# A change to a kernel

A Trainium2 kernel in Tile for eight cores. Each change is traced through the code before it is run; then its result is given, and at the end why.

## The inputs

From the reference program:

~~~python
D_MODEL = 1024
BATCH = 1
SEQ = 2048
DEPTH = 1
CHUNK = 64
D_MIX = D_MODEL
D_LRU = D_MIX // 2
D_ATTN = D_MIX - D_LRU
HEAD_DIM = 64
N_ATTN_HEADS = D_ATTN // HEAD_DIM
LRU_BLOCKS = 8
LRU_BLOCK_W = D_LRU // LRU_BLOCKS
CONV_W = 4
LRU_C = 8.0
Q_BLOCK = 128
N_IN = 2 * D_LRU + 4 * D_ATTN + N_ATTN_HEADS
DEEPNORM_ALPHA = (2.0 * DEPTH) ** 0.25
DEEPNORM_BETA = (8.0 * DEPTH) ** -0.25
LN_EPS = 1e-5
NEG_INF = -1e30
kernel_name = "hymba_rglru_fox_adaln_deepnorm"
_first_inputs = setup_float32
_narrow_inputs = setup_float32
~~~

The reference program's inputs, by name, type and shape, before any split over the cores:

~~~text
x: bfloat16 [1, 2048, 1024]
c: bfloat16 [1, 1024]
w_ada: bfloat16 [1, 1024, 3072]
b_ada: bfloat16 [1, 3072]
w_in: bfloat16 [1, 1024, 3080]
b_fgate: bfloat16 [1, 8]
conv_w: bfloat16 [1, 4, 512]
conv_b: bfloat16 [1, 512]
w_gate_a: bfloat16 [1, 8, 64, 64]
b_gate_a: bfloat16 [1, 512]
w_gate_x: bfloat16 [1, 8, 64, 64]
b_gate_x: bfloat16 [1, 512]
lru_lambda: bfloat16 [1, 512]
norm_lru: bfloat16 [1, 512]
norm_attn: bfloat16 [1, 512]
w_out: bfloat16 [1, 1024, 1024]
ln_gain: bfloat16 [1, 1024]
ln_bias: bfloat16 [1, 1024]
~~~

## The kernel

This version passes the check below.

~~~python
import contextlib
import math
from concourse import mybir, bass
from concourse.libnrt import PhysicalAddress, get_dma_mask_from_physical, logical_to_physical_core_id
AF = mybir.ActivationFunctionType
OP = mybir.AluOpType
AX = mybir.AxisListType
ET = mybir.EngineType
ALL = ("core_a", "core_b", "hbm")
NEG = -1e30
ALPHA = 2.0 ** 0.25
EPS = 1e-5
def input_shard_spec():
    return {
        "x": (None, ALL, None),
        "w_ada": (None, None, ALL),
        "b_ada": (None, ALL),
        "conv_w": (None, None, ALL),
        "conv_b": (None, ALL),
        "w_gate_a": (None, ALL, None, None),
        "b_gate_a": (None, ALL),
        "w_gate_x": (None, ALL, None, None),
        "b_gate_x": (None, ALL),
        "lru_lambda": (None, ALL),
        "norm_lru": (None, ALL),
        "norm_attn": (None, ALL),
    }
def kernel(tc, ins, outs):
    nc = tc.nc
    bf = mybir.dt.bfloat16
    f32 = mybir.dt.float32
    out = outs[0]
    G = [list(range(8))]
    V, S, P, T = nc.vector, nc.scalar, nc.gpsimd, nc.tensor
    with (
        tc.sbuf_pool(name="big", bufs=1) as big,
        tc.sbuf_pool(name="work", bufs=2) as work,
        tc.psum_pool(name="ps", bufs=2) as ps,
    ):
        every = [big.tile([128, 8, 8, 64], bf, name=f"every{j}") for j in range(4)]
        modall = big.tile([128, 8, 3], f32, name="modall")
        lfc = big.tile([128, 8, 2], f32, name="lfc")
        rml = big.tile([128, 8, 66], f32, name="rml")
        rma = [big.tile([64, 8, 128], bf, name=f"rma{t}") for t in range(2)]
        rsa = [big.tile([128, 8, 1], f32, name=f"rsa{t}") for t in range(2)]
        gath = [big.tile([128, 8, 1024], bf, name=f"gath{t}") for t in range(2)]
        def build(cc, order):
            s_ev, s_mod, s_lf, s_l, s_a, s_s, s_g = (
                cc.sems[0:4], cc.sems[4], cc.sems[5], cc.sems[6], cc.sems[7:9], cc.sems[9:11], cc.sems[11:19])
            def bcast(dst, src, sem, **kw):
                inc = cc.remote_dma_broadcast_einops(dst, src, remote_sem=sem, **kw)
                cc.wait_inc(sem, inc, acquire=[dst])
            S.preload_act_table_set("silu_and_others")
            cst = big.tile([8, 128], bf, name="cst")
            nc.sync.dma_start(out=cst[:], in_=ins["c"][0].rearrange("(k p) -> k p", k=8))
            xt = [big.tile([128, 1024], bf, name=f"xt{t}") for t in range(2)]
            nc.sync.dma_start(out=xt[0][:], in_=ins["x"][0, 0:128, :])
            wada = work.tile([128, 8, 384], bf, name="wada", tag="E", bufs=1)
            nc.sync.dma_start(out=wada[:], in_=ins["w_ada"][0].rearrange("(k p) n -> p k n", k=8))
            badas = big.tile([1, 384], bf, name="badas")
            nc.sync.dma_start(out=badas[:], in_=ins["b_ada"][:, :])
            nc.sync.dma_start(out=xt[1][:], in_=ins["x"][0, 128:256, :])
            pid = nc.sync.partition_id()
            wr = [big.tile([128, 8, 2, 64], bf, name=f"wr{m}") for m in range(3)]
            def load_w(m):
                for g in range(2):
                    src = ins["w_in"][0, :, bass.ds(pid * 64 + 512 * (2 * m + g), 64)]
                    nc.sync.dma_start(out=wr[m][:, :, g, :], in_=src.rearrange("(k p) f -> p k f", k=8))
            load_w(1)
            load_w(0)
            ident = big.tile([128, 128], bf, name="ident")
            P.memset(ident[:], 0.0)
            P.affine_select(out=ident[:], in_=ident[:], compare_op=OP.not_equal, fill=1.0, base=0,
                            pattern=[[-1, 128]], channel_multiplier=1)
            mhalf = big.tile([128, 8], f32, name="mhalf")
            P.memset(mhalf[:], -0.5)
            warm = big.tile([128, 512], bf, name="warm")
            V.memset(warm[:], 0.5)
            onesb = big.tile([128, 128], bf, name="onesb")
            V.memset(onesb[:], 1.0)
            onesf = big.tile([128, 128], f32, name="onesf")
            V.memset(onesf[:], 1.0)
            tiny = big.tile([128, 1], f32, name="tiny")
            V.memset(tiny[:], 1e-37)
            lnh = big.tile([128, 1], f32, name="lnh")
            V.memset(lnh[:], math.log(0.5))
            eps = big.tile([128, 1], f32, name="eps")
            V.memset(eps[:], EPS)
            zerob = big.tile([128, 128], bf, name="zerob")
            V.memset(zerob[:], 0.0)
            bones = big.tile([128, 2], bf, name="bones")
            V.memset(bones[:], 0.0)
            V.memset(bones[0:64, 0:1], 1.0)
            V.memset(bones[64:128, 1:2], 1.0)
            mones = big.tile([3, 128], bf, name="mones")
            V.memset(mones[:], -1.0)
            identf = big.tile([128, 128], f32, name="identf")
            P.tensor_copy(identf[:], ident[:])
            wf = big.tile([128, 8, 8], bf, name="wf")
            def keep_warm(n):
                pw = ps.tile([128, 2, 512], f32, name="pw", tag="w")
                for i in range(n):
                    T.matmul(pw[:, i % 2, :], onesb[:], warm[:], start=True, stop=True)
            cact = work.tile([8, 128], bf, name="cact")
            S.activation(cact[:], cst[:], AF.Silu)
            pc = ps.tile([128, 512], f32, name="pc", tag="pv")
            T.transpose(pc[:, 0:4].bitcast(bf), cact[:], ident[0:8, 0:8])
            cT = big.tile([128, 8], bf, name="cT")
            V.tensor_copy(cT[:], pc[:, 0:4].bitcast(bf))
            keep_warm(2)
            rs_, ag_ = [], []
            def ln_stats(t):
                st = work.tile([128, 2, 6], f32, name="st")
                for hh in range(2):
                    V.bn_stats(st[:, hh, :], xt[t][:, 512 * hh:512 * hh + 512])
                ag = work.tile([128, 2], f32, name="ag")
                V.bn_aggr(ag[:], st[:].rearrange("p a b -> p (a b)"))
                ve = work.tile([128, 1], f32, name="ve")
                V.tensor_scalar(ve[:], ag[:, 1:2], EPS, None, OP.add)
                rs = work.tile([128, 1], f32, name="rs")
                P.tensor_tensor(rs[:], ve[:], mhalf[:, 0:1], OP.pow)
                rs_.append(rs)
                ag_.append(ag)
            mine = [big.tile([128, 2, 8, 64], bf, name=f"mine{t}") for t in range(2)]
            def ln_apply(t):
                return ln_flip(ln_norm(t))
            def ln_norm(t):
                xh = work.tile([128, 1024], bf, name="xh", tag="xh", bufs=3)
                V.tensor_scalar(xh[:], xt[t][:], ag_[t][:, 0:1], rs_[t][:], OP.subtract, OP.mult)
                return xh
            def ln_flip(xh):
                pTs = []
                for kh in range(2):
                    pT = ps.tile([128, 2, 512], f32, name="pT", tag="w")[:, 0, :]
                    pTb = pT[:, 0:256].bitcast(bf).rearrange("p (k t) -> p k t", k=4)
                    for k in range(4):
                        kt = 4 * kh + k
                        T.transpose(pTb[:, k, :], xh[:, 128 * kt:128 * kt + 128], ident[:])
                    pTs.append(pTb.rearrange("p k (j t) -> p j k t", j=2))
                return pTs
            def ln_evac(t, pTs):
                V.tensor_copy(mine[t][:, :, 0:4, :], pTs[0])
                S.copy(mine[t][:, :, 4:8, :], pTs[1])
            def gather(t):
                for j in range(2):
                    bcast(every[2 * t + j][:], mine[t][:, j], s_ev[2 * t + j], repeat="R p k t -> S p R k t")
            ln_stats(0)
            pT0 = ln_apply(0)
            pm = ps.tile([128, 512], f32, name="pm", tag="pv")
            for i in range(3):
                for k in range(8):
                    T.matmul(pm[:, i:i + 1], wada[:, k, 128 * i:128 * i + 128], cT[:, k:k + 1],
                             start=(k == 0), stop=False)
                T.matmul(pm[:, i:i + 1], badas[:, 128 * i:128 * i + 128], onesb[0:1, 0:1],
                         start=False, stop=True)
            modc = big.tile([128, 3], f32, name="modc")
            V.tensor_copy(modc[:], pm[:, 0:3])
            keep_warm(8)
            bcast(modall[:], modc[:], s_mod, repeat="R p f -> S p R f")
            mod = modall[:].rearrange("p r i -> p (r i)")
            ln_evac(0, pT0)
            gather(0)
            P.memset(wf[:, 0, 0:1], 0.0)
            P.memset(wr[2][:, 0, 0, 0:1], 0.0)
            nc.sync.dma_start(out=wf[:], in_=ins["w_in"][0, :, 3072:3080].rearrange("(k p) f -> p k f", k=8))
            load_w(2)
            ln_stats(1)
            scl = big.tile([128, 8], f32, name="scl")
            V.tensor_scalar(scl[:], mod[:, 8:16], 1.0, None, OP.add)
            shb = big.tile([128, 8], bf, name="shb")
            V.tensor_copy(shb[:], mod[:, 0:8])
            wm = [big.tile([128, 8, 128], bf, name=f"wm{m}") for m in range(3)]
            bcol = big.tile([128, 3], f32, name="bcol")
            def modulate(m):
                for k in range(8):
                    V.tensor_scalar(wm[m][:, k, :], wr[m][:, k].rearrange("p g f -> p (g f)"), scl[:, k:k + 1], None,
                                    OP.mult)
            def wbias(m):
                pb = ps.tile([128, 512], f32, name="pb", tag="pv")
                for k in range(8):
                    T.matmul(pb[:, 0:1], wr[m][:, k].rearrange("p g f -> p (g f)"),
                             shb[:, k:k + 1], start=(k == 0), stop=(k == 7))
                V.tensor_copy(bcol[:, m:m + 1], pb[:, 0:1])
            qa = big.tile([128, 2048], bf, name="qa")
            ka = big.tile([128, 2048], bf, name="ka")
            xrB = big.tile([128, 1027], bf, name="xrB")
            sz = big.tile([128, 1024], bf, name="sz")
            vza = big.tile([128, 2048], bf, name="vza")
            def tok(ap, j):
                return ap.rearrange("p (r j t) -> p r j t", j=4, t=64)[:, :, j, :]
            def inproj_steps(j, m):
                pj = ps.tile([128, 512], f32, name="pj", **(dict(tag="s") if m < 2 else dict(tag="pv")))
                for k in range(8):
                    T.matmul(pj[:], wm[m][:, k, :], every[j][:, :, k, :], start=(k == 0), stop=(k == 7))
                    if k % 2 and k < 7:
                        yield
                pv3 = pj[:].rearrange("p (r t) -> p r t", r=8)
                if m == 0:
                    for h in range(2):
                        sl = slice(64 * h, 64 * h + 64)
                        V.tensor_scalar(tok(xrB[sl, 3:1027], j), pv3[0:64, 4 * h:4 * h + 4, :], bcol[0:64, 0:1], None,
                                        OP.add)
                    for h in range(2):
                        sl = slice(64 * h, 64 * h + 64)
                        S.activation(tok(sz[sl, :], j), pv3[64:128, 4 * h:4 * h + 4, :], AF.Silu,
                                     bias=bcol[64:128, 0:1])
                elif m == 1:
                    V.tensor_scalar(tok(qa[0:64, :], j), pv3[0:64], bcol[0:64, 1:2], 0.125, OP.add, OP.mult)
                    V.tensor_scalar(tok(ka[0:64, :], j), pv3[64:128], bcol[64:128, 1:2], None, OP.add)
                else:
                    S.activation(tok(vza[0:64, :], j), pv3[0:64], AF.Identity, bias=bcol[0:64, 2:3])
                    S.activation(tok(vza[64:128, :], j), pv3[64:128], AF.Silu, bias=bcol[64:128, 2:3])
            def inproj(j, m):
                for _ in inproj_steps(j, m):
                    pass
            modulate(1)
            wbias(1)
            xh1 = ln_norm(1)
            first = inproj_steps(0, 1)
            for _ in range(3):
                next(first)
            pT1 = ln_flip(xh1)
            ln_evac(1, pT1)
            next(first, None)
            gather(1)
            modulate(0)
            wbias(0)
            inproj(1, 1)
            triU = big.tile([128, 128], f32, name="triU")
            P.affine_select(out=triU[:], in_=onesf[:], compare_op=OP.is_ge, fill=0.0, base=0,
                            pattern=[[1, 128]], channel_multiplier=-1)
            maskqk = big.tile([128, 128], bf, name="maskqk")
            P.affine_select(out=maskqk[:], in_=zerob[:], compare_op=OP.is_ge, fill=NEG, base=0,
                            pattern=[[-1, 128]], channel_multiplier=1)
            maskkq = big.tile([128, 128], bf, name="maskkq")
            P.affine_select(out=maskkq[:], in_=zerob[:], compare_op=OP.is_ge, fill=NEG, base=0,
                            pattern=[[1, 128]], channel_multiplier=-1)
            wga = big.tile([128, 128], bf, name="wga")
            wgx = big.tile([128, 128], bf, name="wgx")
            P.memset(wga[:], 0.0)
            P.memset(wgx[:], 0.0)
            P.memset(qa[64:128, :], 0.0)
            P.memset(ka[64:128, :], 1.0)
            P.memset(xrB[0:64, 0:3], 0.0)
            bfg = big.tile([128, 8], bf, name="bfg")
            nc.sync.dma_start(out=bfg[:], in_=ins["b_fgate"][0].partition_broadcast(128))
            prow = big.tile([10, 2, 64], bf, name="prow")
            nc.sync.dma_start(out=prow[0:4, 0, :], in_=ins["conv_w"][0])
            for i, n in enumerate(["conv_b", "b_gate_a", "b_gate_x", "lru_lambda", "norm_lru", "norm_attn"]):
                nc.sync.dma_start(out=prow[4 + i:5 + i, 0, :], in_=ins[n][:, :])
            for h in range(2):
                sl = slice(64 * h, 64 * h + 64)
                nc.sync.dma_start(out=wga[sl, sl], in_=ins["w_gate_a"][0, 0])
                nc.sync.dma_start(out=wgx[sl, sl], in_=ins["w_gate_x"][0, 0])
            nc.sync.dma_start(out=qa[64:67, :], in_=mones[:].unsqueeze(1).to_broadcast([3, 16, 128]))
            P.tensor_copy(prow[:, 1, :], prow[:, 0, :])
            wfm = big.tile([128, 8, 8], bf, name="wfm")
            V.tensor_tensor(wfm[:], wf[:], scl[:].unsqueeze(2).to_broadcast([128, 8, 8]), OP.mult)
            inproj(0, 0)
            lfo = big.tile([128, 8, 2], f32, name="lfo")
            pf = ps.tile([128, 512], f32, name="pf", tag="pv")
            for k in range(8):
                T.matmul(pf[:, 16:24], shb[:, k:k + 1].to_broadcast([128, 128]), wf[:, k, :],
                         start=(k == 0), stop=(k == 7), skip_group_check=True)
            for t in range(2):
                for j in range(2):
                    for k in range(8):
                        T.matmul(pf[64 * j:64 * j + 64, 8 * t:8 * t + 8], mine[t][:, j, k, :], wfm[:, k, :],
                                 start=(k == 0), stop=(k == 7), skip_group_check=True)
            fz = work.tile([128, 2, 8], f32, name="fz")
            bff = work.tile([128, 8], f32, name="bff")
            V.tensor_tensor(bff[:], pf[:, 16:24], bfg[:], OP.add)
            V.tensor_tensor(fz[:], pf[:, 0:16].rearrange("p (t h) -> p t h", t=2),
                            bff[:].unsqueeze(1).to_broadcast([128, 2, 8]), OP.add)
            fab = work.tile([128, 2, 8], f32, name="fab")
            V.scalar_tensor_tensor(fab[:], fz[:], -1.0, fz[:], OP.mult, OP.max)
            S.preload_act_table_set("natural_log_exp_and_others")
            S.activation(fab[:], fab[:], AF.Exp, scale=-1.0)
            S.activation(fab[:], fab[:], AF.Ln, bias=1.0)
            V.scalar_tensor_tensor(lfo[:].rearrange("p h t -> p t h"), fz[:], 0.0, fab[:], OP.min, OP.subtract)
            bcast(lfc[:], lfo[:], s_lf, rearrange="R p S t -> S p R t")
            inproj(2, 1)
            pp = ps.tile([128, 512], f32, name="pp", tag="pv")
            T.transpose(pp[:, 0:5].bitcast(bf), prow[:].rearrange("r h c -> r (h c)"), ident[0:10, 0:10])
            pcol = big.tile([128, 10], f32, name="pcol")
            V.tensor_copy(pcol[:], pp[:, 0:5].bitcast(bf))
            cw, cb, lam = pcol[:, 0:4], pcol[:, 4:5], pcol[:, 7:8]
            sp = big.tile([128, 8], f32, name="sp")
            V.scalar_tensor_tensor(sp[:, 0:1], lam, -1.0, lam, OP.mult, OP.max)
            V.tensor_scalar(sp[:, 3:4], lam, -1.0, 0.0, OP.mult, OP.max)
            S.activation(sp[:, 1:2], sp[:, 0:1], AF.Exp, scale=-1.0)
            S.activation(sp[:, 2:3], sp[:, 1:2], AF.Ln, bias=1.0)
            S.preload_act_table_set("silu_and_others")
            inproj(1, 0)
            V.tensor_tensor(sp[:, 4:5], sp[:, 3:4], sp[:, 2:3], OP.add)
            sp4 = big.tile([128, 4], f32, name="sp4")
            V.tensor_scalar(sp4[:, 0:1], sp[:, 4:5], 4.0, None, OP.mult)
            V.tensor_scalar(sp4[:, 1:2], sp[:, 4:5], -4.0, None, OP.mult)
            V.tensor_scalar(sp4[:, 2:3], sp[:, 4:5], -8.0, None, OP.mult)
            hb = big.tile([128, 2], f32, name="hb")
            V.tensor_scalar(hb[:], pcol[:, 5:7], 0.5, None, OP.mult)
            dg = big.tile([128, 4, 128], bf, name="dg")
            for k in range(4):
                V.tensor_scalar(dg[:, k, :], ident[:], cw[:, k:k + 1], None, OP.mult)
            lf2 = lfc[:].rearrange("p r t -> p (r t)")
            cs = work.tile([128, 16], f32, name="cs")
            V.tensor_tensor_scan(cs[:], onesf[:, 0:16], lf2, 0.0, OP.mult, OP.add)
            cx = work.tile([128, 16], f32, name="cx")
            V.tensor_tensor(cx[:], cs[:], lf2, OP.subtract)
            inproj(3, 1)
            pd = ps.tile([128, 512], f32, name="pd", tag="pv")
            T.matmul(pd[:, 0:16], triU[:], lf2, start=True, stop=False)
            T.matmul(pd[:, 0:16], onesf[:], cx[:], start=False, stop=True)
            dd = work.tile([128, 16], f32, name="dd")
            V.tensor_copy(dd[:], pd[:, 0:16])
            d3 = work.tile([128, 3, 16], bf, name="d3")
            V.tensor_copy(d3[:, 0, :], dd[:])
            V.tensor_tensor(dd[:], dd[:], d3[:, 0, :], OP.subtract)
            V.tensor_copy(d3[:, 1, :], dd[:])
            V.tensor_tensor(dd[:], dd[:], d3[:, 1, :], OP.subtract)
            V.tensor_copy(d3[:, 2, :], dd[:])
            inproj(2, 0)
            modulate(2)
            wbias(2)
            pdt = ps.tile([128, 512], f32, name="pdt", tag="pv")
            pdb = pdt[0:48, 0:64].bitcast(bf)
            T.transpose(pdb, d3[:].rearrange("p s c -> p (s c)"), ident[:])
            drow = work.tile([48, 128], bf, name="drow")
            V.tensor_copy(drow[:], pdb)
            for s in range(3):
                nc.sync.dma_start(out=ka[64 + s:65 + s, :], in_=drow[16 * s:16 * s + 16, :])
                nc.sync.dma_start(out=qa[67 + s:68 + s, :], in_=drow[16 * s:16 * s + 16, :])
            inproj(3, 0)
            V.tensor_copy(xrB[64:128, 0:3], xrB[0:64, 1024:1027])
            va = big.tile([128, 16, 128], bf, name="va")
            P.memset(va[:, :, 0:64], 1.0)
            xa = [big.tile([128, 1024], f32, name=f"xa{t}") for t in range(2)]
            for t in range(2):
                P.tensor_scalar(xa[t][:], xt[t][:], ALPHA, None, OP.mult)
            wo = big.tile([128, 8, 1024], bf, name="wo")
            wov = ins["w_out"][0].rearrange("(k p) n -> p k n", k=8)
            nc.sync.dma_start(out=wo[:, 0:4], in_=wov[:, 0:4])
            nc.sync.dma_start(out=wo[:, 4:8], in_=wov[:, 4:8])
            gainb = big.tile([128, 1024], bf, name="gainb")
            biasb = big.tile([128, 1024], bf, name="biasb")
            nc.sync.dma_start(out=gainb[:], in_=ins["ln_gain"][0].partition_broadcast(128))
            nc.sync.dma_start(out=biasb[:], in_=ins["ln_bias"][0].partition_broadcast(128))
            pgt = ps.tile([128, 2, 512], f32, name="pgt", tag="w")
            for k in range(8):
                T.matmul(pgt[:, k // 4, 128 * (k % 4):128 * (k % 4) + 128],
                         mod[:, 16 + k:17 + k].to_broadcast([128, 128]), identf[:], start=True, stop=True)
            gateb = work.tile([128, 1024], bf, name="gateb", bufs=1)
            S.copy(gateb[:], pgt[:].rearrange("p a b -> p (a b)"))
            xc = big.tile([128, 1024], bf, name="xc")
            pcv = ps.tile([128, 2, 512], f32, name="pcv", tag="w")
            for n in range(2):
                for k in range(4):
                    T.matmul(pcv[:, n, :], dg[:, k, :], xrB[:, 512 * n + k:512 * n + k + 512],
                             start=(k == 0), stop=(k == 3))
            S.activation(xc[:], pcv[:].rearrange("p a b -> p (a b)"), AF.Identity, bias=cb)
            msl = big.tile([128, 8, 66], f32, name="msl")
            mslb = msl[:].bitcast(bf)
            msa = [big.tile([128, 8, 128], bf, name=f"msa{t}") for t in range(2)]
            qsa = [big.tile([128, 8, 1], f32, name=f"qsa{t}") for t in range(2)]
            ysq = work.tile([128, 2048], bf, name="ysq", tag="E", bufs=1)
            def sel(ap, t, g, lo):
                return ap.rearrange("p (s t i) -> p s t i", t=2, i=128)[:, 4 * g + lo:4 * g + 4, t, :]
            def rowmax(t, g):
                nm = work.tile([128, 4], bf, name="nm")
                for i in range(4):
                    qt = 8 * g + 2 * i + t
                    nk = 128 * (qt + 1)
                    nch = (nk + 511) // 512
                    nmt = work.tile([128, 4], f32, name="nmt")
                    for ch in range(nch):
                        w = min(512, nk - 512 * ch)
                        sp_ = ps.tile([128, 512], f32, name="s1", tag="s")
                        last = ch == nch - 1
                        T.matmul(sp_[:, 0:w], qa[:, 128 * qt:128 * qt + 128], ka[:, 512 * ch:512 * ch + w],
                                 start=True, stop=not last)
                        if last:
                            T.matmul(sp_[:, w - 128:w], ident[:], maskqk[:], start=False, stop=True)
                        V.tensor_reduce(nmt[:, ch:ch + 1], sp_[:, 0:w], axis=AX.X, op=OP.max, negate=True)
                        if last:
                            V.tensor_reduce(nm[:, i:i + 1], nmt[:, 0:nch], axis=AX.X, op=OP.min)
                        yield
                pmr = ps.tile([128, 512], f32, name="pmr", tag="s")
                for i in range(4):
                    T.matmul(pmr[96:97, 128 * i:128 * i + 128], nm[:, i:i + 1], ident[:], start=True, stop=True)
                S.copy(sel(qa[96:97, :], t, g, 0), pmr[96:97, :].rearrange("p (s i) -> p s i", s=4))
            def key_pairs(t, g):
                kmax = 8 * g + 6 + t
                kt = 0
                while kt <= kmax:
                    lo = max(0, (kt - t - 8 * g + 1) // 2)
                    pair = [kt]
                    if kt + 1 <= kmax and max(0, (kt + 2 - t - 8 * g) // 2) == lo:
                        pair.append(kt + 1)
                    yield t, g, pair, lo, kmax
                    kt += len(pair)
            def scores(t, g, pair, lo, kmax):
                n = 128 * (4 - lo)
                st2 = ps.tile([128, 2, 512], f32, name="st2", tag="w")
                for a, k in enumerate(pair):
                    diag = k >= 8 * g + t and (k - t) % 2 == 0
                    T.matmul(st2[:, a, 0:n], ka[:, 128 * k:128 * k + 128], sel(qa[:], t, g, lo),
                             start=True, stop=not diag)
                    if diag:
                        T.matmul(st2[:, a, 0:128], ident[:], maskkq[:], start=False, stop=True)
                pt = work.tile([128, 2, 512], bf, name="pt", bufs=4)
                S.activation(pt[:, 0:len(pair), 0:n], st2[:, 0:len(pair), 0:n], AF.Exp)
                return pt
            pvas = {}
            def values(t, g, pair, lo, kmax, pt):
                n = 128 * (4 - lo)
                if pair[0] == 0:
                    pvas[t, g] = ps.tile([128, 512], f32, name="pva", tag="pv")
                pva = pvas[t, g]
                for a, k in enumerate(pair):
                    T.matmul(pva[:, 512 - n:512], va[:, k, :], pt[:, a, 0:n], start=(k == 0), stop=(k == kmax),
                             skip_group_check=True)
                return pair[-1] == kmax
            def epilogue(t, g):
                pva = pvas[t, g]
                final = (t, g) == (1, 1)
                rc = work.tile([128, 512], f32, name="rc", bufs=1)
                S.activation(rc[64:128, :], pva[0:64, :], AF.Ln)
                S.activation(rc[64:128, :], rc[64:128, :], AF.Exp, scale=-1.0)
                ya = work.tile([128, 512], bf, name="ya")
                V.tensor_tensor(ya[64:128, :], pva[64:128, :], rc[64:128, :], OP.mult)
                yv = ya[64:128, :].rearrange("p (s i) -> p s i", s=4)
                if final:
                    S.activation(sel(ysq[64:128, :], t, g, 0), yv, AF.Square)
                else:
                    V.tensor_tensor(sel(ysq[64:128, :], t, g, 0), yv, yv, OP.mult)
                V.tensor_tensor(msa[t][64:128, 4 * g:4 * g + 4, :], yv, sel(vza[64:128, :], t, g, 0), OP.mult)
            def steps(f, n):
                for _ in range(n):
                    next(f, None)
            def rest(f):
                for _ in f:
                    pass
            def sumsq(dst, lo, ts, tag="s"):
                pss = ps.tile([128, 512], f32, name="pss", tag=tag)
                for c, t in enumerate(ts):
                    for s in range(8):
                        T.matmul(pss[:, 8 * c + s:8 * c + s + 1],
                                 ysq[lo:lo + 64, 256 * s + 128 * t:256 * s + 128 * t + 128],
                                 onesb[lo:lo + 64, 0:1], start=True, stop=True)
                V.tensor_copy(dst, pss[:, 0:8 * len(ts)].rearrange("p (c s) -> p s c", s=8))
            def exchange_lru():
                sumsq(msl[:, :, 64:66], 0, (0, 1))
                bcast(rml[:], msl[:], s_l, rearrange="R p S f -> S p R f")
            def exchange(t):
                bcast(rma[t][:], msa[t][64:128], s_a[t], rearrange="R p S f -> S p R f")
                sumsq(qsa[t][:], 64, (t,), "s" if t == 0 else "pv")
                bcast(rsa[t][:], qsa[t][:], s_s[t], rearrange="R p S f -> S p R f")
            def gating():
                for k in range(8):
                    P.tensor_tensor(wo[:, k, :], wo[:, k, :], gateb[:], OP.mult)
                    yield
            def pairs(dst, src):
                sv = src.rearrange("p (a h) f -> p a h f", h=2)
                for h in range(2):
                    V.tensor_copy(dst[64 * h:64 * h + 64], sv[:, :, h, :])
            def early(t):
                yl = work.tile([128, 4, 128], bf, name="yl", bufs=1)
                pairs(yl, rml[64 * t:64 * t + 64].bitcast(bf)[:, :, 0:128])
                r1 = work.tile([128, 1], f32, name="r1")
                V.tensor_reduce(r1[:], rml[:, :, 64 + t:65 + t].rearrange("p r c -> p c r"), axis=AX.X, op=OP.add)
                S.activation(r1[:], r1[:], AF.Ln, scale=1.0 / 512, bias=eps[:])
                S.activation(r1[:], r1[:], AF.Exp, scale=-0.5)
                yield
                for n in range(2):
                    sl = slice(512 * n, 512 * n + 512)
                    pq = ps.tile([128, 512], f32, name="pq", tag="s")
                    for k in range(4):
                        T.matmul(pq[:], yl[:, k, :], wo[:, k, sl], start=(k == 0), stop=(k == 3))
                    V.scalar_tensor_tensor(xa[t][:, sl], pq[:], r1[:], xa[t][:, sl], OP.mult, OP.add)
                    yield
            def late(t, yo):
                yp = work.tile([128, 4, 128], bf, name="yp", bufs=1)
                pairs(yp, rma[t][:])
                ss = work.tile([128, 2], f32, name="ss")
                V.tensor_reduce(ss[:, 0:1], rsa[t][:].rearrange("p r c -> p c r"), axis=AX.X, op=OP.add)
                gg = work.tile([128, 2], f32, name="gg")
                S.activation(gg[:, 0:1], ss[:, 0:1], AF.Ln, scale=1.0 / 512, bias=eps[:])
                S.activation(gg[:, 0:1], gg[:, 0:1], AF.Exp, scale=0.5)
                V.tensor_scalar(ss[:, 1:2], ss[:, 0:1], EPS / 512, EPS * EPS, OP.mult, OP.add)
                po = [ps.tile([128, 512], f32, name=f"po{n}", tag="s") for n in range(2)]
                for n in range(2):
                    T.matmul(po[n][:], onesb[:], warm[:], start=True, stop=True)
                yield
                S.activation(po[0][:], xa[t][:, 0:512], AF.Identity, scale=gg[:, 0:1])
                V.tensor_scalar(po[1][:], xa[t][:, 512:1024], gg[:, 0:1], None, OP.mult)
                yield
                st = work.tile([128, 2, 6], f32, name="st3")
                for n in range(2):
                    sl = slice(512 * n, 512 * n + 512)
                    for k in range(4):
                        T.matmul(po[n][:], yp[:, k, :], wo[:, 4 + k, sl], start=False, stop=(k == 3),
                                 skip_group_check=True)
                    V.bn_stats(st[:, n, :], po[n][:])
                    yield
                ag = work.tile([128, 2], f32, name="ag3")
                V.bn_aggr(ag[:], st[:].rearrange("p a b -> p (a b)"))
                rs = work.tile([128, 1], f32, name="rs3")
                S.activation(rs[:], ag[:, 1:2], AF.Ln, bias=ss[:, 1:2])
                S.activation(rs[:], rs[:], AF.Exp, scale=-0.5)
                nmr = work.tile([128, 1], f32, name="nmr")
                V.scalar_tensor_tensor(nmr[:], ag[:, 0:1], -1.0, rs[:], OP.mult, OP.mult)
                xn = work.tile([128, 1024], bf, name="xn", tag="xh", bufs=3)
                S.activation(xn[:, 0:512], po[0][:], AF.Identity, scale=rs[:], bias=nmr[:])
                V.tensor_scalar(xn[:, 512:1024], po[1][:], ag[:, 0:1], rs[:], OP.subtract, OP.mult)
                for q in range(4):
                    sl = slice(256 * q, 256 * q + 256)
                    V.tensor_tensor(xn[:, sl], xn[:, sl], gainb[:, sl], OP.mult)
                    V.tensor_tensor(yo[:, sl], xn[:, sl], biasb[:, sl], OP.add)
            def collect(t, yo, cols, sems):
                for arm in tc.SwitchCoreId([ET.Pool, ET.SP], n=128):
                    lr = arm.logical % 8
                    base = arm.logical - lr
                    ph = [logical_to_physical_core_id(base + r, arm.node_id_4, trn_type="TRN2") for r in range(8)]
                    masks = [get_dma_mask_from_physical(p, ph[0]) for p in ph]
                    pa = PhysicalAddress.from_phys(ph[0])
                    ov = out[0].rearrange("(r t p) d -> t p r d", t=2, p=128)[t]
                    for c, sem in zip(cols, sems):
                        cc.remote_dma(gath[t][:, lr, c], yo[:, c], remote_sem=sem, pid=pa.pnc, routing_id=pa.rid,
                                      dma_engine_mask=masks[lr])
                        if lr == 0:
                            cc.wait_inc(sem, sum(bin(m).count("1") for m in masks), acquire=[gath[t][:, :, c]])
                            nc.sync.dma_start(out=ov[:, :, c], in_=gath[t][:, :, c])
            order.close()
            order.enter_context(tc.manual_schedule(engines={ET.PE, ET.Activation, ET.Pool, ET.SP}))
            rm00, rm01, rm10, rm11 = rowmax(0, 0), rowmax(0, 1), rowmax(1, 0), rowmax(1, 1)
            for _ in inproj_steps(0, 2):
                steps(rm00, 1)
            steps(rm00, 1)
            tg = []
            for gi, wg in enumerate((wga, wgx)):
                pg = ps.tile([128, 2, 512], f32, name="pg", tag="w")
                for n in range(2):
                    T.matmul(pg[:, n, :], wg[:], xc[:, 512 * n:512 * n + 512], start=True, stop=True)
                if gi == 0:
                    tt = work.tile([128, 1024], f32, name="tr", tag="L", bufs=3)
                else:
                    tt = work.tile([128, 1024], bf, name="ti", tag="xh", bufs=3)
                S.activation(tt[:], pg[:].rearrange("p a b -> p (a b)"), AF.Tanh, bias=hb[:, gi:gi + 1], scale=0.5)
                tg.append(tt)
                steps(rm00, 1)
            th = big.tile([128, 1024], bf, name="th")
            for _ in inproj_steps(1, 2):
                steps(rm01, 1)
            rest(rm00)
            S.activation(th[:], tg[0][:], AF.Tanh, scale=sp4[:, 0:1], bias=sp4[:, 0:1])
            for _ in inproj_steps(2, 2):
                steps(rm01, 1)
            steps(rm01, 2)
            for _ in inproj_steps(3, 2):
                steps(rm01, 1)
            steps(rm01, 1)
            S.preload_act_table_set("natural_log_exp_and_others")
            a2 = big.tile([128, 1024], bf, name="a2")
            la = work.tile([128, 1024], f32, name="la", tag="L", bufs=3)
            lm = work.tile([128, 1024], f32, name="lm", tag="L", bufs=3)
            hs = big.tile([128, 1024], bf, name="hs")
            hini = work.tile([128, 1], f32, name="hini")
            def vtrans():
                for hv in range(2):
                    pvt = ps.tile([128, 512], f32, name="pvt", tag="pv")
                    pvb = pvt[:].bitcast(bf)[:, 0:512].rearrange("p (c f) -> p c f", c=8)
                    for c in range(8):
                        T.transpose(pvb[:, c, :], vza[0:64, 1024 * hv + 128 * c:1024 * hv + 128 * c + 128],
                                    ident[0:64, 0:64])
                    V.tensor_copy(va[:, 8 * hv:8 * hv + 8, 64:128], pvb)
                V.tensor_scalar(vza[64:128, :], vza[64:128, :], pcol[64:128, 9:10], None, OP.mult)
            def lru():
                S.activation(a2[:], tg[0][:], AF.Exp, scale=sp4[:, 2:3], bias=sp4[:, 2:3])
                P.tensor_tensor(tg[1][:], tg[1][:], xc[:], OP.mult)
                P.tensor_tensor(tg[1][:], tg[1][:], xc[:], OP.add)
                V.tensor_scalar(a2[:], a2[:], 1.0, None, OP.add)
                V.tensor_tensor(a2[:], a2[:], th[:], OP.mult)
                yield
                S.activation(la[:], tg[0][:], AF.Exp, scale=sp4[:, 1:2], bias=sp4[:, 1:2])
                V.tensor_scalar(sz[:], sz[:], pcol[:, 8:9], None, OP.mult)
                yield
                S.activation(lm[:], a2[:], AF.Ln, bias=tiny[:])
                yield
                S.activation(a2[:], lm[:], AF.Exp, scale=0.5, bias=lnh[:])
                V.tensor_tensor(a2[:], a2[:], tg[1][:], OP.mult)
                yield
                V.tensor_tensor_scan(hs[0:64, :], la[0:64, :], a2[0:64, :], 0.0, OP.mult, OP.add)
                V.tensor_copy(hini[64:128, :], hs[0:64, 1023:1024])
                P.tensor_tensor(ysq[0:64, 0:1024], hs[0:64, :], hs[0:64, :], OP.mult)
                yield
                V.tensor_tensor_scan(hs[64:128, :], la[64:128, :], a2[64:128, :], hini[64:128, :], OP.mult, OP.add)
                P.tensor_tensor(ysq[0:64, 1024:2048], hs[64:128, :], hs[64:128, :], OP.mult)
                yield
                for h in range(2):
                    sl = slice(64 * h, 64 * h + 64)
                    for t in range(2):
                        hv = hs[sl, :].rearrange("p (s t i) -> p s t i", t=2, i=128)[:, :, t, :]
                        zv = sz[sl, :].rearrange("p (s t i) -> p s t i", t=2, i=128)[:, :, t, :]
                        V.tensor_tensor(mslb[64 * t:64 * t + 64, 4 * h:4 * h + 4, 0:128], hv, zv, OP.mult)
                    yield
            L = lru()
            yo = [work.tile([128, 1024], bf, name=f"yo{t}", bufs=1) for t in range(2)]
            C = gating()
            E0, E1, L0, L1 = early(0), early(1), late(0, yo[0]), late(1, yo[1])
            stream = [p for tg_ in ((0, 0), (0, 1), (1, 0), (1, 1)) for p in key_pairs(*tg_)]
            fill = {
                0: [(rm01, 2)], 1: [(L, 1), (rm01, 20), (rm10, 1)], 2: [(rm10, 2)], 3: [(L, 1), (rm10, 2)],
                4: [(rm10, 1), (C, 3)], 5: [(L, 1), (rm10, 20), (rm11, 1)], 6: [(L, 1), (rm11, 2)],
                7: [(rm11, 2), (C, 1)],
                8: [(rm11, 2), (C, 1)], 9: [(rm11, 2), (C, 1)], 10: [(rm11, 2), (C, 1)], 11: [(rm11, 2), (C, 1)],
                12: [(rm11, 20), (L, 1)], 13: [(L, 1)], 14: [(L, 1)], 15: [(L, 1)],
                17: [(E0, 1)], 19: [(E0, 1)], 20: [(E0, 1), (E1, 1)], 21: [(E1, 1)], 22: [(E1, 1), (L0, 1)], 23: [(L0, 1)],
            }
            queue = []
            def drain_one():
                p, pt = queue.pop(0)
                if values(*p, pt):
                    epilogue(p[0], p[1])
            for i, p in enumerate(stream):
                queue.append((p, scores(*p)))
                if i == 1:
                    vtrans()
                if len(queue) > 2:
                    drain_one()
                if i == 16:
                    exchange_lru()
                    exchange(0)
                for f, n in fill.get(i, []):
                    steps(f, n)
            quarters = [slice(256 * c, 256 * c + 256) for c in range(4)]
            drain_one()
            drain_one()
            steps(L0, 2)
            exchange(1)
            rest(L0)
            collect(0, yo[0], quarters, s_g[0:4])
            keep_warm(9)
            rest(L1)
            collect(1, yo[1], quarters, s_g[4:8])
        shared = [e[:] for e in every] + [modall[:], lfc[:]] + [rml[:]] + [r[:] for r in rma + rsa] + [g[:] for g in gath]
        with tc.collective(replica_groups=G, shared_outs=shared, sems=19) as cc:
            with contextlib.ExitStack() as order:
                order.enter_context(tc.manual_schedule(engines={ET.PE, ET.Activation, ET.DVE, ET.Pool, ET.SP}))
                build(cc, order)
~~~

## The check

Each version is built for the chip and then run in the instruction-level simulator with its race detector on. The run must end, and the outputs must be finite and agree with the reference within bounds. A version can fail by a data race, a semaphore race, a deadlock, NaN or inf, wrong values, a read of memory that it has not written, or a refusal by the build. The simulator fills memory that was never written with NaN and refuses most reads of bytes that still belong to an earlier tile. Tile gives a tile its slot at its first write; tiles of one tag take their slots in the order in which the code first writes them, while other ready work may be reordered; a deadlock over slots is found when the kernel is built.

## Change 1, to the kernel above

~~~diff
--- before.py
+++ after.py
@@ -169,6 +169,8 @@
             V.tensor_scalar(scl[:], mod[:, 8:16], 1.0, None, OP.add)
             shb = big.tile([128, 8], bf, name="shb")
             V.tensor_copy(shb[:], mod[:, 0:8])
+            gtb = big.tile([128, 8], bf, name="gtb")
+            V.tensor_copy(gtb[:], mod[:, 16:24])
             wm = [big.tile([128, 8, 128], bf, name=f"wm{m}") for m in range(3)]
             bcol = big.tile([128, 3], f32, name="bcol")
             def modulate(m):
@@ -188,8 +190,8 @@
             vza = big.tile([128, 2048], bf, name="vza")
             def tok(ap, j):
                 return ap.rearrange("p (r j t) -> p r j t", j=4, t=64)[:, :, j, :]
-            def inproj_steps(j, m):
-                pj = ps.tile([128, 512], f32, name="pj", **(dict(tag="s") if m < 2 else dict(tag="pv")))
+            def inproj_steps(j, m, tag=None):
+                pj = ps.tile([128, 512], f32, name="pj", tag=tag or ("s" if m < 2 else "pv"))
                 for k in range(8):
                     T.matmul(pj[:], wm[m][:, k, :], every[j][:, :, k, :], start=(k == 0), stop=(k == 7))
                     if k % 2 and k < 7:
@@ -210,11 +212,18 @@
                 else:
                     S.activation(tok(vza[0:64, :], j), pv3[0:64], AF.Identity, bias=bcol[0:64, 2:3])
                     S.activation(tok(vza[64:128, :], j), pv3[64:128], AF.Silu, bias=bcol[64:128, 2:3])
-            def inproj(j, m):
-                for _ in inproj_steps(j, m):
+            def inproj(j, m, tag=None):
+                for _ in inproj_steps(j, m, tag):
                     pass
             modulate(1)
             wbias(1)
+            gateb = big.tile([128, 1024], bf, name="gateb")
+            for n in range(2):
+                pgt = ps.tile([128, 512], f32, name="pgt", tag="s")
+                for k in range(4):
+                    T.matmul(pgt[:, 128 * k:128 * k + 128],
+                             gtb[:, 4 * n + k:4 * n + k + 1].to_broadcast([128, 128]), ident[:], start=True, stop=True)
+                S.copy(gateb[:, 512 * n:512 * n + 512], pgt[:])
             xh1 = ln_norm(1)
             first = inproj_steps(0, 1)
             for _ in range(3):
@@ -291,6 +300,23 @@
             S.activation(sp[:, 1:2], sp[:, 0:1], AF.Exp, scale=-1.0)
             S.activation(sp[:, 2:3], sp[:, 1:2], AF.Ln, bias=1.0)
             S.preload_act_table_set("silu_and_others")
+            inproj(3, 1)
+            lf2 = lfc[:].rearrange("p r t -> p (r t)")
+            cs = work.tile([128, 16], f32, name="cs")
+            V.tensor_tensor_scan(cs[:], onesf[:, 0:16], lf2, 0.0, OP.mult, OP.add)
+            cx = work.tile([128, 16], f32, name="cx")
+            V.tensor_tensor(cx[:], cs[:], lf2, OP.subtract)
+            pd = ps.tile([128, 512], f32, name="pd", tag="pv")
+            T.matmul(pd[:, 0:16], triU[:], lf2, start=True, stop=False)
+            T.matmul(pd[:, 0:16], onesf[:], cx[:], start=False, stop=True)
+            dd = work.tile([128, 16], f32, name="dd")
+            V.tensor_copy(dd[:], pd[:, 0:16])
+            d3 = work.tile([128, 3, 16], bf, name="d3")
+            V.tensor_copy(d3[:, 0, :], dd[:])
+            V.tensor_tensor(dd[:], dd[:], d3[:, 0, :], OP.subtract)
+            V.tensor_copy(d3[:, 1, :], dd[:])
+            V.tensor_tensor(dd[:], dd[:], d3[:, 1, :], OP.subtract)
+            V.tensor_copy(d3[:, 2, :], dd[:])
             inproj(1, 0)
             V.tensor_tensor(sp[:, 4:5], sp[:, 3:4], sp[:, 2:3], OP.add)
             sp4 = big.tile([128, 4], f32, name="sp4")
@@ -302,36 +328,17 @@
             dg = big.tile([128, 4, 128], bf, name="dg")
             for k in range(4):
                 V.tensor_scalar(dg[:, k, :], ident[:], cw[:, k:k + 1], None, OP.mult)
-            lf2 = lfc[:].rearrange("p r t -> p (r t)")
-            cs = work.tile([128, 16], f32, name="cs")
-            V.tensor_tensor_scan(cs[:], onesf[:, 0:16], lf2, 0.0, OP.mult, OP.add)
-            cx = work.tile([128, 16], f32, name="cx")
-            V.tensor_tensor(cx[:], cs[:], lf2, OP.subtract)
-            inproj(3, 1)
-            pd = ps.tile([128, 512], f32, name="pd", tag="pv")
-            T.matmul(pd[:, 0:16], triU[:], lf2, start=True, stop=False)
-            T.matmul(pd[:, 0:16], onesf[:], cx[:], start=False, stop=True)
-            dd = work.tile([128, 16], f32, name="dd")
-            V.tensor_copy(dd[:], pd[:, 0:16])
-            d3 = work.tile([128, 3, 16], bf, name="d3")
-            V.tensor_copy(d3[:, 0, :], dd[:])
-            V.tensor_tensor(dd[:], dd[:], d3[:, 0, :], OP.subtract)
-            V.tensor_copy(d3[:, 1, :], dd[:])
-            V.tensor_tensor(dd[:], dd[:], d3[:, 1, :], OP.subtract)
-            V.tensor_copy(d3[:, 2, :], dd[:])
-            inproj(2, 0)
-            modulate(2)
-            wbias(2)
             pdt = ps.tile([128, 512], f32, name="pdt", tag="pv")
             pdb = pdt[0:48, 0:64].bitcast(bf)
             T.transpose(pdb, d3[:].rearrange("p s c -> p (s c)"), ident[:])
             drow = work.tile([48, 128], bf, name="drow")
             V.tensor_copy(drow[:], pdb)
-            for s in range(3):
-                nc.sync.dma_start(out=ka[64 + s:65 + s, :], in_=drow[16 * s:16 * s + 16, :])
-                nc.sync.dma_start(out=qa[67 + s:68 + s, :], in_=drow[16 * s:16 * s + 16, :])
-            inproj(3, 0)
-            V.tensor_copy(xrB[64:128, 0:3], xrB[0:64, 1024:1027])
+            d48 = drow[:].rearrange("(s c) p -> s c p", s=3)
+            nc.sync.dma_start(out=ka[64:67, :].rearrange("s (c p) -> s c p", c=16), in_=d48)
+            nc.sync.dma_start(out=qa[67:70, :].rearrange("s (c p) -> s c p", c=16), in_=d48)
+            modulate(2)
+            wbias(2)
+            inproj(2, 0, "pv")
             va = big.tile([128, 16, 128], bf, name="va")
             P.memset(va[:, :, 0:64], 1.0)
             xa = [big.tile([128, 1024], f32, name=f"xa{t}") for t in range(2)]
@@ -345,19 +352,6 @@
             biasb = big.tile([128, 1024], bf, name="biasb")
             nc.sync.dma_start(out=gainb[:], in_=ins["ln_gain"][0].partition_broadcast(128))
             nc.sync.dma_start(out=biasb[:], in_=ins["ln_bias"][0].partition_broadcast(128))
-            pgt = ps.tile([128, 2, 512], f32, name="pgt", tag="w")
-            for k in range(8):
-                T.matmul(pgt[:, k // 4, 128 * (k % 4):128 * (k % 4) + 128],
-                         mod[:, 16 + k:17 + k].to_broadcast([128, 128]), identf[:], start=True, stop=True)
-            gateb = work.tile([128, 1024], bf, name="gateb", bufs=1)
-            S.copy(gateb[:], pgt[:].rearrange("p a b -> p (a b)"))
-            xc = big.tile([128, 1024], bf, name="xc")
-            pcv = ps.tile([128, 2, 512], f32, name="pcv", tag="w")
-            for n in range(2):
-                for k in range(4):
-                    T.matmul(pcv[:, n, :], dg[:, k, :], xrB[:, 512 * n + k:512 * n + k + 512],
-                             start=(k == 0), stop=(k == 3))
-            S.activation(xc[:], pcv[:].rearrange("p a b -> p (a b)"), AF.Identity, bias=cb)
             msl = big.tile([128, 8, 66], f32, name="msl")
             mslb = msl[:].bitcast(bf)
             msa = [big.tile([128, 8, 128], bf, name=f"msa{t}") for t in range(2)]
@@ -533,9 +527,22 @@
             order.close()
             order.enter_context(tc.manual_schedule(engines={ET.PE, ET.Activation, ET.Pool, ET.SP}))
             rm00, rm01, rm10, rm11 = rowmax(0, 0), rowmax(0, 1), rowmax(1, 0), rowmax(1, 1)
+            tiles = (x for r in (rm00, rm01, rm10, rm11) for x in r)
+            for _ in inproj_steps(3, 0, "pv"):
+                steps(tiles, 1)
+            V.tensor_copy(xrB[64:128, 0:3], xrB[0:64, 1024:1027])
+            steps(tiles, 1)
+            xc = big.tile([128, 1024], bf, name="xc")
+            pcv = ps.tile([128, 2, 512], f32, name="pcv", tag="w")
+            for n in range(2):
+                for k in range(4):
+                    T.matmul(pcv[:, n, :], dg[:, k, :], xrB[:, 512 * n + k:512 * n + k + 512],
+                             start=(k == 0), stop=(k == 3))
+                steps(tiles, 1)
+            S.activation(xc[:], pcv[:].rearrange("p a b -> p (a b)"), AF.Identity, bias=cb)
             for _ in inproj_steps(0, 2):
-                steps(rm00, 1)
-            steps(rm00, 1)
+                steps(tiles, 1)
+            steps(tiles, 1)
             tg = []
             for gi, wg in enumerate((wga, wgx)):
                 pg = ps.tile([128, 2, 512], f32, name="pg", tag="w")
@@ -547,18 +554,15 @@
                     tt = work.tile([128, 1024], bf, name="ti", tag="xh", bufs=3)
                 S.activation(tt[:], pg[:].rearrange("p a b -> p (a b)"), AF.Tanh, bias=hb[:, gi:gi + 1], scale=0.5)
                 tg.append(tt)
-                steps(rm00, 1)
+                steps(tiles, 1)
             th = big.tile([128, 1024], bf, name="th")
             for _ in inproj_steps(1, 2):
-                steps(rm01, 1)
-            rest(rm00)
+                steps(tiles, 1)
             S.activation(th[:], tg[0][:], AF.Tanh, scale=sp4[:, 0:1], bias=sp4[:, 0:1])
-            for _ in inproj_steps(2, 2):
-                steps(rm01, 1)
-            steps(rm01, 2)
-            for _ in inproj_steps(3, 2):
-                steps(rm01, 1)
-            steps(rm01, 1)
+            for j in (2, 3):
+                for _ in inproj_steps(j, 2):
+                    steps(tiles, 1)
+                steps(tiles, 1)
             S.preload_act_table_set("natural_log_exp_and_others")
             a2 = big.tile([128, 1024], bf, name="a2")
             la = work.tile([128, 1024], f32, name="la", tag="L", bufs=3)
@@ -609,12 +613,12 @@
             E0, E1, L0, L1 = early(0), early(1), late(0, yo[0]), late(1, yo[1])
             stream = [p for tg_ in ((0, 0), (0, 1), (1, 0), (1, 1)) for p in key_pairs(*tg_)]
             fill = {
-                0: [(rm01, 2)], 1: [(L, 1), (rm01, 20), (rm10, 1)], 2: [(rm10, 2)], 3: [(L, 1), (rm10, 2)],
-                4: [(rm10, 1), (C, 3)], 5: [(L, 1), (rm10, 20), (rm11, 1)], 6: [(L, 1), (rm11, 2)],
-                7: [(rm11, 2), (C, 1)],
-                8: [(rm11, 2), (C, 1)], 9: [(rm11, 2), (C, 1)], 10: [(rm11, 2), (C, 1)], 11: [(rm11, 2), (C, 1)],
-                12: [(rm11, 20), (L, 1)], 13: [(L, 1)], 14: [(L, 1)], 15: [(L, 1)],
-                17: [(E0, 1)], 19: [(E0, 1)], 20: [(E0, 1), (E1, 1)], 21: [(E1, 1)], 22: [(E1, 1), (L0, 1)], 23: [(L0, 1)],
+                0: [(tiles, 2)], 1: [(L, 1), (tiles, 2)], 2: [(L, 1), (tiles, 2)], 3: [(L, 1), (tiles, 2)],
+                4: [(tiles, 2), (C, 3)], 5: [(L, 1), (tiles, 2)], 6: [(tiles, 2)],
+                7: [(tiles, 2), (C, 1)], 8: [(tiles, 2), (C, 1)], 9: [(tiles, 20), (L, 1), (C, 1)], 10: [(L, 1), (C, 1)],
+                11: [(L, 1), (C, 1)], 12: [(L, 1)],
+                15: [(E0, 1)], 16: [(E0, 1)], 17: [(E0, 1), (E1, 1)], 18: [(E1, 1)],
+                19: [(E1, 1), (L0, 1)], 20: [(L0, 1)], 21: [(L0, 1)], 22: [(L0, 1)], 23: [(L0, 1)],
             }
             queue = []
             def drain_one():
@@ -627,17 +631,18 @@
                     vtrans()
                 if len(queue) > 2:
                     drain_one()
+                if i == 13:
+                    exchange_lru()
                 if i == 16:
-                    exchange_lru()
                     exchange(0)
                 for f, n in fill.get(i, []):
                     steps(f, n)
             quarters = [slice(256 * c, 256 * c + 256) for c in range(4)]
             drain_one()
             drain_one()
-            steps(L0, 2)
+            rest(L0)
+            keep_warm(5)
             exchange(1)
-            rest(L0)
             collect(0, yo[0], quarters, s_g[0:4])
             keep_warm(9)
             rest(L1)
~~~

### Trace

1. Hunks in order.
 - New tile `gtb` [128,8] bf16, copied from `mod[:, 16:24]`.
 - `inproj_steps` and `inproj` take an optional tag.
 - `gateb` moves from `work` to `big` (2048 bytes per partition in both) and is built early through two `pgt` tiles of tag "s", from bf16 `gtb` and `ident`.
 - `inproj(3, 1)` and the `cs`/`pd`/`d3` chain move ahead of `inproj(1, 0)`.
 - Six row DMAs of `drow` become two three-dimensional DMAs from `d48`. `inproj(2, 0, "pv")` follows `wbias(2)`, and `inproj(3, 0)` leaves this place.
 - The old `pgt` and `xc` blocks are removed. `inproj_steps(3, 0, "pv")`, the `xrB` halo copy and `xc` move after the second `manual_schedule`.
 - The four rowmax generators are chained into `tiles`.
 - The `fill` table, the trigger of `exchange_lru` and the tail order change.

2. Gate. Is `gtb` written before use? `V.tensor_copy(gtb[:], mod[:, 16:24])` follows the broadcast that acquires `modall`, and precedes `pgt`. The product of the broadcast column and `ident` gives, at column j, gate value j of chunk 4n+k, so the order is the old one. Each of the four matmuls in a bank has `start=True`. The Trainium skill's PSUM page says that this clears bits and not data, and no column accumulates later, so the four blocks stand. `S.copy` drains each `pgt` before `first` needs a third "s" slot. `gateb` was bf16 already.

3. PSUM slots in the first schedule. Tag "s" has 2 banks, "pv" 2 and "w" 2×2, which makes 8. The "pv" order becomes pd, pdt, pb, pj(2,0), and then pj(3,0). `pd` is drained into `dd`, `pdt` into `drow`, `pb` into `bcol`, and pj by DVE and ACT. No tile has to outlive two successors. `inproj(3, 1)` needs only `wm[1]`, `bcol[:, 1:2]` and `every[3]`, all issued earlier. The scan reads `lfc` after its broadcast has been waited for.

4. The merged row DMAs.
 - Old source for s=1: `drow[16:32, :]`, 16 partitions in dim 0 and 128 elements in dim 1. The destination is one row of 2048.
 - New source: `d48 = drow[:].rearrange("(s c) p -> s c p", s=3)`. `drow` is [48,128] in SBUF, with `s c` on its partition axis. The pattern has dim 0 = s, count 3, stepping 16 partitions; dim 1 = c, count 16, stepping one partition; dim 2 = p, count 128.
 - The destination `ka[64:67, :].rearrange("s (c p) -> s c p", c=16)` splits only the free axis: three partitions, 16 runs of 128. That side is regular.

5. Does the source reach partitions 0..47? The Trainium skill's DMA page warns of exactly an SBUF-side pattern whose non-leading dim steps whole partitions: it builds, but the partition is taken from dim 0 and later steps run inside that partition's row. Under that rule s=0, c=0 reads `drow` partition 0, bytes 0..255, correctly. At s=0, c=1 the read is at partition 0, bytes 256..511, beyond the 256-byte row. At s=1, c=7 it is at partition 16, bytes 1792..2047, and at s=2, c=15 at partition 32, bytes 3840..4095. All but c=0 lie outside `drow`.

6. What lies there? `drow` has `work` bufs=2 and is written once, so an adjacent second slot would hold nothing. Placement is not printed, but 3840 bytes past the tile on partitions 0, 16 and 32 belong to other tiles or to nobody. The exemption on that page concerns a destination walked through a shape register; this is a plain source. Could the two partition dims fold into one of 48? By the steps alone they match, since 16 steps of one partition equal one step of s. No printed line folds the source. The old slices kept all partition stepping in dim 0. This suspicion does not close. If an executor follows flat indexing instead, c=1 is partition 1 and the values equal the old ones; the printed lines do not settle which one the simulator follows.

7. Chained rowmax. Tiles per generator: q tiles 0,2,4,6 give 1+1+2+2 = 6; (0,1) gives 3+3+4+4 = 14; (1,0) gives 6; (1,1) gives 14. The total is 40. Pulls before the stream: 3+1 with pj(3,0), 2 in `pcv`, 3+1, 2 in the gates, 3, then 4 and 4, which makes 23. The `pmr` of (0,0) comes on pull 7, of (0,1) on pull 21, of (1,0) on pull 27 and of (1,1) on pull 41.

8. Are those soon enough? `key_pairs` gives 4, 8, 4 and 8 entries, so the groups begin at i = 0, 4, 12 and 16. Pulls reach 23 before i=0, 25 after i=0, 27 after i=1, and 41 after i=8. Each `pmr` therefore precedes its group's `scores`. Row 96 is read as zero by each group's own rowmax, as required.

9. `L` has eight yields, and fill steps it at i = 1,2,3,5,9,10,11,12: eight. `exchange_lru` at i=13 finds `ysq[0:64]` and both `mslb` halves written. `C` gets 3+1+1+1+1+1 = 8 by i=11, so all `wo` blocks are scaled before `E0` uses them at i=16.

10. Drains lag by two: (0,1) ends at index 11 and is drained at i=13, so `msa[0]` is complete for `exchange(0)` at i=16. `E0` takes 15, 16, 17; `E1` takes 17, 18, 19, each three parts. `E0` comes before `E1` in the list at 17, which suits `yl` with bufs=1.

11. Could `L0` block "s"? It is first stepped at i=19 after the last `E1`, and holds both "s" banks as `po`. Steps at 19..23 are five, the fifth running past the last yield, so both are drained at i=23. No "s" tile is requested in between: `tiles` is exhausted, and `exchange(1)` uses "pv". No cycle appears.

12. Conv move. `xrB[64:128, 0:3]` is copied after pj(3,0) is evacuated, and the `pcv` matmuls follow. `xc` is written before the gate matmuls and before `lru`. Silu and Tanh precede the next preload. The two semaphore groups `s_l` and `s_a`/`s_s` stay distinct, so the earlier exchange shares no count.

13. Weighing. The schedule counts all agree, and the arithmetic is unchanged. The one open fault is the `d48` source, met at the first of the two DMAs, ahead of every score. By the stated rule it reads past `drow` into bytes unwritten or of other tiles, so the likely first failure is such a read, with NaN or wrong scores behind it. A refusal by the build is less likely, because the same warning says that such a pattern builds. A pass remains possible if the simulator walks the pattern flat.

Verdict before the run: it reads memory that it has not written, or goes out of bounds (chance of passing: 45 in 100).

### Result

The version read memory that it had not written, or went out of bounds.

~~~text
concourse.bass_interp.WorkerFailure: Worker process crashed during simulation: 1 (exit code 1), 2 (exit code 1), 3 (exit code 1), 4 (exit code 1), 5 (exit code 1), 6 (exit code 1), 7 (exit code 1), 8 (exit code 1)
Worker 1 raised ValueError: drow_544: access pattern [[2048, 3], [1, 2048]] at element offset 0, with 2-byte elements, spans bytes [0, 4096) of each partition, counted from the tensor's first byte there, but the tensor's bytes there are [0, 256). On trn2 a run past the end does not wrap into the next partition: it lands on whatever is allocated after the tensor in the same one. Keep the access inside the tensor, or allocate one tensor that covers the whole range
(The other workers' errors are in this exception's `raised`, and on stderr.)
~~~

## Trying a fix

Step 5 already found this. The message's `[[2048, 3], [1, 2048]]` on `drow` is `d48` with `c` and `p` folded; it spans bytes 0 to 4096 where the tensor has 256. A source with partitions only in dim 0 is needed for both `ka` and `qa`.

~~~diff
--- before.py
+++ after.py
@@ -334,7 +334,7 @@
             drow = work.tile([48, 128], bf, name="drow")
             V.tensor_copy(drow[:], pdb)
-            d48 = drow[:].rearrange("(s c) p -> s c p", s=3)
-            nc.sync.dma_start(out=ka[64:67, :].rearrange("s (c p) -> s c p", c=16), in_=d48)
-            nc.sync.dma_start(out=qa[67:70, :].rearrange("s (c p) -> s c p", c=16), in_=d48)
+            for s in range(3):
+                nc.sync.dma_start(out=ka[64 + s:65 + s, :], in_=drow[16 * s:16 * s + 16, :])
+                nc.sync.dma_start(out=qa[67 + s:68 + s, :], in_=drow[16 * s:16 * s + 16, :])
             modulate(2)
             wbias(2)
~~~

Each source is now 16 partitions of 128 elements, inside `drow`, and fills one row of 2048, as in the passing kernel. No tile or slot is added. The early gate, the moved convolution, the chained `tiles` and the new `fill` stay, and none of them has run past this point. The counts show 23 pulls before the stream, eight steps of `L` and `po` drained at i = 23, so a hidden second fault is possible but not expected. Chance of passing: 86 in 100.

The patched version passed the check.

The pass confirms the diagnosis: with `drow[16 * s:16 * s + 16, :]` as each source, nothing is refused and the values agree. The patch cures the fault and adds no order beyond what the row copies need. It gives up the merge of six row DMAs into two. The early gate, the moved convolution, the chained `tiles` and the new `fill` pass with it, but no run tested any of them alone; the patched version was not run on a chip.

## Why change 1 failed

The deciding rule, on the Trainium skill's DMA page, is that an SBUF-side pattern takes its partition from dim 0 alone. Before the change, each source slice kept all partition stepping there.

On a chip the fault would do harm. The page, from trn2 measurements, says such a pattern builds, runs and mis-addresses, so 15 of every 16 blocks of these `ka` and `qa` rows would be foreign bytes (not run).

The trace in hindsight. The forecast was right. Steps 4 and 5 decided it, and they hold: they put `c` in a non-leading dim and followed it out of the row. Recounted, steps 7 to 9 hold too: 40 rowmax tiles, 23 pulls before the stream and 41 after i=8, groups of 4, 8, 4 and 8, eight yields of `L`. The patched version passed with these counts unchanged.

The result settles the doubt of steps 6 and 13: this simulator applies the dim-0 rule and does not walk the pattern flat. Step 13's "NaN or wrong scores behind it" was never reached, since the access itself was refused. Step 6's remark on what lies past `drow` rests on unprinted placement.

To carry over. When the SBUF side of a DMA, source or destination, splits the partition axis, as through a `rearrange`, write out the step of every dim on that side. A non-leading dim that steps partitions runs on inside the row of the partition that dim 0 gives, except in a destination walked through a shape register.
